# A change to a kernel

A Trainium2 kernel in Tile. Each change is traced through the code before it is run; then its result is given, and at the end why.

## The inputs

From the reference program:

~~~python
D_MODEL = 1024
BATCH = 1
SEQ = 1024
DEPTH = 2
DEC_BATCH = 1
DEC_SEQ = 64
PAST_LEN = 512
CHUNK = 64
N_MIXERS = 2
N_ATTN_LAYERS = (DEPTH + 1) // 2
N_SSM_LAYERS = DEPTH // 2
N_HEADS = 16
N_KV_HEADS = 4
HEAD_DIM = D_MODEL // N_HEADS
Q_PER_KV = N_HEADS // N_KV_HEADS
QKV_DIM = (N_HEADS + 2 * N_KV_HEADS) * HEAD_DIM
ROT_DIM = HEAD_DIM // 4
ROPE_THETA = 500000.0
WINDOW = 128
BAND_CHUNKS = WINDOW // CHUNK
GROUP_SIZE = 16
N_GROUPS = D_MODEL // GROUP_SIZE
STATE_DIM = 64
D_FF = 2816
CONV_WIDTH = 3
NORM_EPS = 1e-6
NEG_INF = -1e30
kernel_name = 'swa_sink_s5_convffn_stream_step'
_drawn_inputs = setup_inputs
def setup_inputs(seed: int = 0) -> dict:
    key = jax.random.key(seed)
    ks = iter(jax.random.split(key, 40))
    f32 = jnp.float32
    def nrm(shape, scale=1.0):
        return jax.random.normal(next(ks), shape, f32) * scale
    na, ns = N_ATTN_LAYERS, N_SSM_LAYERS
    win_rows = min(WINDOW, PAST_LEN)
    lam_im = jnp.pi * jnp.arange(STATE_DIM, dtype=f32)[None, None, :] + nrm((ns, N_GROUPS, STATE_DIM), 0.01)
    return {
        'x_prompt': nrm((BATCH, SEQ, D_MODEL)),
        'x_sample': nrm((DEC_BATCH, DEC_SEQ, D_MODEL)),
        'cache_k': nrm((na, DEC_BATCH, win_rows, N_KV_HEADS, HEAD_DIM)),
        'cache_v': nrm((na, DEC_BATCH, win_rows, N_KV_HEADS, HEAD_DIM)),
        'state_ssm_re': nrm((ns, DEC_BATCH, N_GROUPS, STATE_DIM), 0.5),
        'state_ssm_im': nrm((ns, DEC_BATCH, N_GROUPS, STATE_DIM), 0.5),
        'cache_conv': nrm((DEPTH, DEC_BATCH, CONV_WIDTH - 1, 2 * D_FF)),
        'g_pre_mix': 1.0 + nrm((DEPTH, D_MODEL), 0.05),
        'g_post_mix': 1.0 + nrm((DEPTH, D_MODEL), 0.05),
        'g_pre_ffn': 1.0 + nrm((DEPTH, D_MODEL), 0.05),
        'g_post_ffn': 1.0 + nrm((DEPTH, D_MODEL), 0.05),
        'w_qkv': nrm((na, D_MODEL, QKV_DIM), D_MODEL ** -0.5),
        'b_qkv': nrm((na, QKV_DIM), 0.02),
        'attn_sinks': nrm((na, N_HEADS), 0.5),
        'w_o': nrm((na, D_MODEL, D_MODEL), D_MODEL ** -0.5),
        'b_o': nrm((na, D_MODEL), 0.02),
        'ssm_lam_re': -0.5 + nrm((ns, N_GROUPS, STATE_DIM), 0.01),
        'ssm_lam_im': lam_im,
        'ssm_log_dt': jax.random.uniform(next(ks), (ns, N_GROUPS), f32, math.log(1e-3), math.log(1e-1)),
        'ssm_b_re': nrm((ns, N_GROUPS, STATE_DIM, GROUP_SIZE), (2 * GROUP_SIZE) ** -0.5),
        'ssm_b_im': nrm((ns, N_GROUPS, STATE_DIM, GROUP_SIZE), (2 * GROUP_SIZE) ** -0.5),
        'ssm_c_re': nrm((ns, N_GROUPS, GROUP_SIZE, STATE_DIM), (2 * STATE_DIM) ** -0.5),
        'ssm_c_im': nrm((ns, N_GROUPS, GROUP_SIZE, STATE_DIM), (2 * STATE_DIM) ** -0.5),
        'ssm_d': nrm((ns, D_MODEL)),
        'w_glu': nrm((ns, D_MODEL, 2 * D_MODEL), D_MODEL ** -0.5),
        'b_glu': nrm((ns, 2 * D_MODEL), 0.02),
        'w_up': nrm((DEPTH, D_MODEL, 2 * D_FF), D_MODEL ** -0.5),
        'conv_w': nrm((DEPTH, CONV_WIDTH, 2 * D_FF), CONV_WIDTH ** -0.5),
        'conv_b': nrm((DEPTH, 2 * D_FF), 0.02),
        'w_down': nrm((DEPTH, D_FF, D_MODEL), D_FF ** -0.5),
    }
def setup_inputs(seed=0):
    import zlib
    import numpy as np
    out = dict(_drawn_inputs(seed))
    spreads = {}
    factors = {'attn_sinks': 8.0, 'ssm_lam_re': 15.91, 'b_glu': 3.101}
    for name, (base, spread) in spreads.items():
        noise = np.random.default_rng([zlib.crc32(name.encode()), seed]).standard_normal(out[name].shape)
        drawn = base * np.exp(spread * noise) if base else spread * noise
        out[name] = jnp.asarray(drawn.astype(out[name].dtype))
    for name, factor in factors.items():
        out[name] = (out[name] * factor).astype(out[name].dtype)
    return out
~~~

## The kernel

This version passes the check below. Parts that the changes do not touch are left out, as marked.

~~~python
import math
from contextlib import ExitStack, contextmanager
import concourse.bass as bass
import concourse.tile as tile
from concourse import mybir
from concourse._compat import with_exitstack
F32 = mybir.dt.float32
F32R = mybir.dt.float32r
I32 = mybir.dt.int32
AF = mybir.ActivationFunctionType
ALU = mybir.AluOpType
AX = mybir.AxisListType
P = 128
D = 1024
KD = 8
SEQ, DEC, PAST = 1024, 64, 512
T = SEQ + DEC
BLK = [(0, 384), (384, 384), (768, 320)]
DFF = 2816
KF = DFF // P
MAGIC = 0x5F3759DF
AHEAD = 2
LOW = 1500
HIGH = 0
NC_ = 137
OBC, OCC, OTB = 128, 320, 576
PRM = 852
class Core:
    def __init__(self, ctx, tc, a):
        self.ctx, self.tc, self.nc, self.a = ctx, tc, tc.nc, a
        nc = self.nc
        pool = lambda n, **k: ctx.enter_context(tc.tile_pool(name=n, bufs=1, **k))
        self.ready, self.wsrc = [], [("w_qk", 8), ("w_qk", 9), ("w_v", 0), ("w_v", 1)] + [("w_qk", m) for m in range(KD)]
        self.wsrc += [("w_o", m) for m in range(KD)]
        for i in range(2):
            for c in range(KF // 2 + 1):
                if c < KF // 2:
                    self.wsrc += [("w_up", i, m + e) for m in (2 * c, 2 * c + 1) for e in (0, KF)]
                if c > 0:
                    self.wsrc += [("w_down", i, 2 * c - 2 + e) for e in range(2)]
            if i == 0:
                self.wsrc += [("w_glu", m + e) for m in range(KD) for e in (0, KD)]
        self.const = pool("const")
        self.wts = pool("wts")
        self.blk = pool("blk")
        self.yp = pool("yp")
        self.tmp = pool("tmp")
        self.small = pool("small")
        self.ps = pool("ps", space=bass.MemoryType.PSUM)
        self.dram = pool("dr", space=bass.MemoryType.DRAM)
        jp = self.col_minus_row()
        self.ident = self.const.tile([P, P], F32, name="ident")
        nc.vector.tensor_scalar(self.ident, jp, 0.0, None, op0=ALU.is_equal)
        self.ones = self.const.tile([P, 1], F32, name="ones")
        nc.vector.memset(self.ones, 1.0 / D)
        pp = a["pp"]
        self.pp = self.const.tile([P, pp.shape[1]], F32, name="ppt")
        nc.gpsimd.dma_start(self.pp, pp)
        self.nsnk = self.const.tile([P, 8], F32, name="nsnk")
        nc.vector.tensor_scalar(self.nsnk, self.pp[:, PPO["snk"]:PPO["snk"] + 8], -1.0, None, op0=ALU.mult)
    def col_minus_row(self):
        jp = self.t4([P, P], "jp", I32)
        self.nc.gpsimd.iota(jp, pattern=[[1, P]], base=0, channel_multiplier=-1)
        return jp
    def bt(self, pool, b, name, dt=F32):
        n = BLK[b][1]
        if b < 2:
            return pool.tile([P, KD, n], dt, name=name, tag=pool.name + "A", bufs=4 if pool is self.blk else 2)
        return pool.tile([P, KD, n], dt, name=name, tag=pool.name + "B", bufs=2 if pool is self.blk else 1)
    def t4(self, shape, name, dt=F32):
        return self.tmp.tile(shape, dt, name=name, tag="t4", bufs=5)
    def big(self, shape, name, dt=F32R):
        return self.wts.tile(shape, dt, name=name, tag="big", bufs=6)
    @contextmanager
    def later(self, n):
        p = self.tc.cur_priority
        self.tc.cur_priority = p + n
        yield
        self.tc.cur_priority = p
    @contextmanager
    def boundary(self):
        with self.tc.tile_pool(name="bd", bufs=1) as self.bd:
            yield
    def n2(self, n, name):
        return self.bd.tile([P, 2, n], F32, name=name, bufs=2)
    def pt(self, shape, name):
        return self.prep.tile(shape, F32, name=name, tag="pt", bufs=2)
    def mm_ps(self, name="mm"):
        return self.ps.tile([P, 512], F32, name=name, tag="mm", bufs=5)
    def sm_ps(self, name="sm"):
        return self.ps.tile([P, 512], F32, name=name, tag="sm", bufs=2)
    @staticmethod
    def staged(units, lag=1):
        live = []
        for u in units + [None] * 8:
            if u is not None:
                live.append(u)
            for v in list(reversed(live)):
                if next(v, StopIteration) is StopIteration:
                    live.remove(v)
    @staticmethod
    def tail_order(n, k):
        return [(m, b) for m in range(n - k) for b in range(3)] + [(m, b) for b in range(3) for m in range(n - k, n)]
    def unit(self, src):
        while len(self.wsrc) and len(self.ready) < 1 + AHEAD:
            x = self.wsrc.pop(0)
            self.ready.append((x, self.load_unit(x)))
        x, w = self.ready.pop(0)
        assert x is src or x == src, "order of use"
        return w
    def load_unit(self, src):
        nc = self.nc
        ap = self.a[src[0]]
        for i in src[1:]:
            ap = ap[i]
        raw = self.wts.tile([P, D], F32, name="raw", bufs=2)
        nc.sync.dma_start(raw, ap)
        w = self.big([P, 2, D], "whl")
        nc.scalar.activation(w[:, 0], raw, AF.Copy)
        nc.vector.tensor_sub(w[:, 1], raw, w[:, 0].bitcast(F32))
        return w
    def mm3(self, out, w, sl, xh, xl, start, stop):
        nc = self.nc
        nc.tensor.matmul(out, w[:, 0, sl], xl, start=start, stop=False)
        nc.tensor.matmul(out, w[:, 0, sl], xh, start=False, stop=False)
        nc.tensor.matmul(out, w[:, 1, sl], xh, start=False, stop=stop)
    def rstd(self, src, n, tag, extra=False, bcast=True):
        nc = self.nc
        acc = self.n2(n, tag)
        nc.scalar.activation(acc, src[:, 0:2], AF.Square)
        for q in range(1, 4):
            sq = self.n2(n, tag)
            nc.scalar.activation(sq, src[:, 2 * q:2 * q + 2], AF.Square)
            nc.vector.tensor_add(acc, acc, sq)
        p0 = self.tc.cur_priority
        self.tc.cur_priority = p0 - HIGH
        cuts = [(c, min(c + P, n)) for c in range(0, n, P)] + ([(n - P, n)] if extra else [])
        pr = self.ps.tile([P, 512], F32, name="pr", tag="sp", bufs=1) if tag == "sqa" else self.sm_ps("pr")
        st = pr[:, 384:]
        for i, (c, e) in enumerate(cuts):
            for h in range(2):
                nc.tensor.matmul(st[:e - c, i:i + 1], acc[:, h, c:e], self.ones, start=h == 0, stop=h == 1)
        nt = len(cuts)
        v = self.small.tile([P, 4, 4], F32, name="nv", bufs=2)
        x, hx, r, t = (v[:, i, :nt] for i in range(4))
        if n % P:
            nc.vector.memset(v, 1.0)
            k = n // P
            nc.vector.tensor_scalar(x[:, :k], st[:, :k], 1e-6, None, op0=ALU.add)
            nc.vector.tensor_scalar(x[:n % P, k:k + 1], st[:n % P, k:k + 1], 1e-6, None, op0=ALU.add)
            if extra:
                nc.vector.tensor_scalar(x[:, k + 1:], st[:, k + 1:nt], 1e-6, None, op0=ALU.add)
        else:
            nc.vector.tensor_scalar(x, st[:, :nt], 1e-6, None, op0=ALU.add)
        ri = r.bitcast(I32)
        nc.vector.tensor_scalar(ri, x.bitcast(I32), 1, None, op0=ALU.logical_shift_right)
        nc.vector.tensor_scalar(hx, x, -0.5, None, op0=ALU.mult)
        nc.vector.tensor_scalar(ri, ri, -1.0, float(MAGIC), op0=ALU.mult, op1=ALU.add)
        for _ in range(3):
            nc.vector.tensor_mul(t, r, r)
            nc.vector.tensor_mul(t, t, hx)
            nc.vector.scalar_tensor_tensor(r, t, 1.5, r, op0=ALU.add, op1=ALU.mult)
        for i, (c, e) in enumerate(cuts[:(n + P - 1) // P] if bcast else []):
            w = e - c
            nc.tensor.transpose(pr[:, c:e], r[:w, i:i + 1].to_broadcast([w, P]), self.ident[:w, :w])
        self.tc.cur_priority = p0
        return pr, r
    def pre_norm(self, xt, b, g, rb, extra=False):
        nc = self.nc
        t0, n = BLK[b]
        hh, hl = self.bt(self.blk, b, "hh", F32R), self.bt(self.blk, b, "hl", F32R)
        for k in range(KD):
            gk = g[:, k:k + 1]
            nc.scalar.activation(hh[:, k], xt[:, k], AF.Copy, scale=gk)
            nc.vector.scalar_tensor_tensor(hl[:, k], xt[:, k], gk, hh[:, k].bitcast(F32), op0=ALU.mult, op1=ALU.subtract)
        pr, r = self.rstd(xt, n, "sqb", extra)
        nc.scalar.activation(rb[:, t0:t0 + n], pr[:, :n], AF.Copy)
        return hh, hl, r
    def post_norm(self, y, b, g, xsrc):
        nc = self.nc
        n = BLK[b][1]
        pr, _ = self.rstd(y, n, "sqa")
        for q in range(4):
            xl = self.n2(n, "xl")
            nc.sync.dma_start(xl, xsrc[:, 2 * q:2 * q + 2])
            for k in range(2 * q, 2 * q + 2):
                nc.vector.scalar_tensor_tensor(y[:, k], y[:, k], g[:, k:k + 1], pr[:, :n], op0=ALU.mult, op1=ALU.mult)
            (nc.gpsimd if q % 2 or b < 2 else nc.vector).tensor_add(y[:, 2 * q:2 * q + 2], y[:, 2 * q:2 * q + 2], xl)
    def ffn(self, i, h, rb, after, side=None):
        nc, tc, a = self.nc, self.tc, self.a
        off = PPO
        cw = lambda j, m: self.pp[:, off["cw"] + (i * 3 + j) * 44 + m:off["cw"] + (i * 3 + j) * 44 + m + 1]
        cb = lambda m: self.pp[:, off["cb"] + i * 44 + m:off["cb"] + i * 44 + m + 1]
        y = [None] * 3
        cst = self.small.tile([P, 44, 2, 2], F32, name="cst", bufs=1)
        def up_start(m):
            w = self.unit(("w_up", i, m))
            u = self.t4([P, T + 4], "u")
            nc.vector.memset(u[:, 0:2], 0.0)
            c0 = off["cc"] + (i * 44 + m) * 2
            nc.vector.tensor_copy(u[:, SEQ + 2:SEQ + 4], self.pp[:, c0:c0 + 2])
            return w, u
        def up_block(w, u, b):
            t0, n = BLK[b]
            ps = self.mm_ps()
            for k in range(KD):
                self.mm3(ps[:, :n], w, slice(k * P, (k + 1) * P), h[b][0][:, k], h[b][1][:, k], k == 0, k == KD - 1)
            np_ = min(n, SEQ - t0)
            nc.vector.tensor_mul(u[:, t0 + 2:t0 + 2 + np_], rb[:, t0:t0 + np_], ps[:, :np_])
            if np_ < n:
                nc.vector.tensor_mul(u[:, SEQ + 4:], rb[:, SEQ:], ps[:, np_:n])
        def up_tile(m):
            if m in first:
                w, u = first.pop(m)
            else:
                w, u = up_start(m)
                for b in range(3):
                    up_block(w, u, b)
            nc.vector.tensor_copy(cst[:, m], bass.AP(tensor=u.tensor, offset=u[:, SEQ:SEQ + 2].offset,
                                                     ap=[u.ap[0], [T + 2 - SEQ, 2], [1, 2]]))
            t = self.t4([P, T + 2], "t")
            nc.scalar.activation(t, u[:, 0:T + 2], AF.Identity, bias=cb(m), scale=cw(0, m))
            nc.vector.scalar_tensor_tensor(t, u[:, 1:T + 3], cw(1, m), t, op0=ALU.mult, op1=ALU.add)
            nc.vector.scalar_tensor_tensor(t, u[:, 2:T + 4], cw(2, m), t, op0=ALU.mult, op1=ALU.add)
            return t
        def g_tile(f):
            ta = up_tile(f)
            nc.scalar.activation(ta, ta, AF.Gelu_apprx_tanh)
            tb = up_tile(KF + f)
            nc.vector.tensor_mul(ta[:, :SEQ], ta[:, :SEQ], tb[:, :SEQ])
            nc.vector.tensor_mul(ta[:, SEQ + 2:], ta[:, SEQ + 2:], tb[:, SEQ + 2:])
            gp = self.big([P, 2, T], "g")
            for s, d, n in ((0, 0, SEQ), (SEQ + 2, SEQ, DEC)):
                nc.scalar.activation(gp[:, 0, d:d + n], ta[:, s:s + n], AF.Copy)
                nc.vector.tensor_sub(gp[:, 1, d:d + n], ta[:, s:s + n], gp[:, 0, d:d + n].bitcast(F32))
            return gp
        def down(c, gs, last):
            ws = [self.unit(("w_down", i, 2 * c + k)) for k in range(2)]
            def part(b):
                t0, n = BLK[b]
                if c == 0:
                    y[b] = self.bt(self.yp, b, "y")
                for m in range(KD):
                    ps = self.mm_ps()
                    for k in range(2):
                        self.mm3(ps[:, :n], ws[k], slice(m * P, (m + 1) * P), gs[k][:, 0, t0:t0 + n], gs[k][:, 1, t0:t0 + n],
                                 k == 0, k == 1)
                    if c == 0:
                        nc.scalar.activation(y[b][:, m], ps[:, :n], AF.Copy)
                    else:
                        nc.vector.tensor_add(y[b][:, m], y[b][:, m], ps[:, :n])
                if last:
                    after(b, y[b])
            for b in range(3):
                part(b)
        first = {m: up_start(m) for m in (0, KF, 1)}
        for b in range(3):
            for w, u in first.values():
                up_block(w, u, b)
        prev = None
        for c in range(KF // 2):
            gs = []
            f_ = 2 * c
            for k in range(2):
                gs.append(g_tile(2 * c + k))
                for _ in range(1 if f_ + k < 3 else 2):
                    if side is not None:
                        with self.later(LOW):
                            next(side, None)
            if prev is not None:
                down(c - 1, prev, False)
            prev = gs
        nc.gpsimd.dma_start(a["o_conv"][i], cst.rearrange("p m s j -> p (m s j)"))
        if side is not None:
            for _ in side:
                pass
            self.hd = []
            self.pms = [self.ssm_pm(q) for q in range(6)]
        with self.boundary():
            down(KF // 2 - 1, prev, True)
    def attention(self, h, rb, after):
        nc, tc, a = self.nc, self.tc, self.a
        off = PPO
        with tc.tile_pool(name="at", bufs=1) as ap:
            kT = ap.tile([P, 2, T + P], F32, name="kT")
            vt = ap.tile([P, 10, 2 * P], F32, name="vt")
            cs = self.big([P, 2, T], "cs", F32)
            bv = self.t4([P, 2 * P], "bv")
            nc.gpsimd.dma_start(cs, a["rope"])
            nc.gpsimd.dma_start(bv, a["b_v"].to_broadcast([P, 2 * P]))
            nc.gpsimd.dma_start(kT[:, :, T:], a["cache_k"])
            nc.gpsimd.dma_start(vt[:, 9], a["cache_v"])
            swap = [i + 8 if i < 8 else i - 8 if i < 16 else i for i in range(32)]
            q = [None] * 3
            def rope_tile(m, dst):
                w = self.unit(("w_qk", m))
                for b, (t0, n) in enumerate(BLK):
                    ps = self.mm_ps()
                    for k in range(KD):
                        self.mm3(ps[:, :n], w, slice(k * P, (k + 1) * P), h[b][0][:, k], h[b][1][:, k], k == 0, k == KD - 1)
                    x = self.t4([P, 2, n], "rx")
                    bc = off["bqkv"] + m
                    nc.vector.tensor_mul(x[:, 0], rb[:, t0:t0 + n], ps[:, :n])
                    nc.scalar.activation(x[:, 0], x[:, 0], AF.Identity, bias=self.pp[:, bc:bc + 1])
                    nc.vector.stream_shuffle(x[:, 1], x[:, 0], swap)
                    nc.gpsimd.tensor_mul(x[:, 1], x[:, 1], cs[:, 1, t0:t0 + n])
                    nc.vector.tensor_mul(x[:, 0], x[:, 0], cs[:, 0, t0:t0 + n])
                    nc.vector.tensor_add(dst(b), x[:, 0], x[:, 1])
            for p in range(2):
                rope_tile(8 + p, lambda b: kT[:, p, BLK[b][0]:BLK[b][0] + BLK[b][1]])
            wv = [self.unit(("w_v", i)) for i in range(2)]
            for tt in range(9):
                b = min(tt // 3, 2)
                o = tt * P - BLK[b][0] if tt < 8 else BLK[2][1] - P
                ps = self.mm_ps()
                for k in range(KD):
                    w, s = wv[k // 4], slice((k % 4) * 256, (k % 4) * 256 + 256)
                    hh, hl = h[b][0][:, k, o:o + P], h[b][1][:, k, o:o + P]
                    nc.tensor.matmul(ps[:, :256], hl, w[:, 0, s], start=k == 0, stop=False)
                    nc.tensor.matmul(ps[:, :256], hh, w[:, 0, s], start=False, stop=False)
                    nc.tensor.matmul(ps[:, :256], hh, w[:, 1, s], start=False, stop=k == KD - 1)
                i = tt - 3 * b if tt < 8 else 3
                nc.vector.scalar_tensor_tensor(vt[:, tt], ps[:, :256], h[b][2][:, i:i + 1], bv, op0=ALU.mult, op1=ALU.add)
            for p in range(2):
                nc.gpsimd.dma_start(a["o_kp"][:, p], kT[:, p, SEQ - P:SEQ])
                nc.gpsimd.dma_start(a["o_ks"][:, p, :64], kT[:, p, T + 64:])
                nc.gpsimd.dma_start(a["o_ks"][:, p, 64:], kT[:, p, SEQ:T])
            nc.gpsimd.dma_start(a["o_vp"], vt[:, 7])
            nc.gpsimd.dma_start(a["o_vs"][:64], vt[64:, 9])
            nc.gpsimd.dma_start(a["o_vs"][64:], vt[64:, 8])
            for b in range(3):
                q[b] = self.bt(self.yp, b, "q")
            for m in range(8):
                rope_tile(m, lambda b: q[b][:, m])
            oh = [None] * 3
            def scores(c, p):
                b = min(c // 6, 2)
                t0 = c * 64 - BLK[b][0]
                odd = c == 16 or c % 2 == 1
                nk = 64 * min(c + 1, 3) if c < 16 else 192
                k0 = max(c - 2, 0) * 64 if c < 16 else SEQ
                if c == 16:
                    tiles = [8, 9]
                elif odd:
                    tiles = [(c - 3) // 2, (c - 1) // 2]
                else:
                    tiles = [(c - 2) // 2, c // 2]
                first = 1 if c < 2 else 0
                qb = self.t4([P, 4, 2, 64], "qb")
                nc.gpsimd.memset(qb[:64, :, 1], 0.0)
                nc.gpsimd.memset(qb[64:, :, 0], 0.0)
                nc.vector.tensor_copy(qb[:64, :, 0], q[b][:64, p * 4:p * 4 + 4, t0:t0 + 64])
                nc.vector.tensor_copy(qb[64:, :, 1], q[b][64:, p * 4:p * 4 + 4, t0:t0 + 64])
                bg = self.big([P, 2, D], "ptT", F32)
                pt = bg[:, 0].rearrange("q (j e k) -> q j e k", j=4, e=4)
                tT = bg[:, 1].rearrange("k (i c) -> k i c", i=2)
                if odd:
                    if c != 1:
                        nc.gpsimd.memset(pt[:, :, 0], 0.0)
                    e0 = 4 - nk // 64
                else:
                    nc.gpsimd.memset(pt[:, :, 3], 0.0)
                    e0 = 3 - nk // 64
                s4 = self.small.tile([P, 5, 4], F32, name="s4", bufs=3)
                mx, nm, sm, es, rr = (s4[:, i] for i in range(5))
                sps = []
                for jj in range(2):
                    ps = self.mm_ps("sps")[:, :2 * nk].rearrange("q (j k) -> q j k", j=2)
                    for j in range(2):
                        nc.tensor.matmul(ps[:, j], qb[:, 2 * jj + j].rearrange("d a q -> d (a q)"), kT[:, p, k0:k0 + nk],
                                         start=True, stop=True)
                    nc.vector.tensor_reduce(mx[:, 2 * jj:2 * jj + 2], ps, axis=AX.X, op=ALU.max)
                    sps.append(ps)
                snk = self.pp[:, off["snk"] + p * 4:off["snk"] + p * 4 + 4]
                nc.vector.scalar_tensor_tensor(nm, mx, -0.125, self.nsnk[:, p * 4:p * 4 + 4], op0=ALU.mult, op1=ALU.min)
                nc.vector.tensor_add(es, snk, nm)
                for j in range(4):
                    nc.scalar.activation(pt[:, j, e0:e0 + nk // 64].rearrange("q e k -> q (e k)"), sps[j // 2][:, j % 2], AF.Exp,
                                         bias=nm[:, j:j + 1], scale=0.125, accum_out=sm[:, j:j + 1])
                nc.scalar.activation(es, es, AF.Exp)
                yield
                nc.vector.tensor_add(sm, sm, es)
                nc.vector.reciprocal(rr, sm)
                pv = pt[:, :, e0:e0 + nk // 64].rearrange("q j e k -> q j (e k)")
                nc.vector.tensor_mul(pv, pv, rr[:, :, None].to_broadcast([P, 4, nk]))
                for i in range(first, 2):
                    ps = self.mm_ps("tps")
                    for j in range(4):
                        nc.tensor.transpose(ps[:, j * P:(j + 1) * P], pt[:, j, 2 * i:2 * i + 2].rearrange("q e k -> q (e k)"),
                                            self.ident)
                    if i == 0:
# ... lines 392 to 396 left out
                for e in range(2):
                    for i in range(first, 2):
                        nc.tensor.matmul(po[64 * e:64 * e + 64, :256],
                                         vt[:, tiles[i], (2 * p + e) * 64:(2 * p + e) * 64 + 64],
                                         tT[:, i].rearrange("k (j a q) -> k a j q", j=4, a=2)[:, e], start=i == first, stop=i == 1)
# ... lines 402 to 424 left out
    def ssm_setup(self):
        nc, a = self.nc, self.a
        NG = 64
        self.prm = self.dram.tile([P, NG, PRM], F32, name="prm")
        self.kd = self.dram.tile([NG * 32, 15, 16], F32, name="kd")
        self.sd = self.dram.tile([P, NG, 2, 16], F32, name="sd")
        self.cf = self.const.tile([P, 5, NG], F32, name="cf")
        self.sg = self.const.tile([P, 2], F32, name="sg")
        nc.vector.memset(self.sg[:64, 0:1], -1.0)
        nc.vector.memset(self.sg[64:, 0:1], 1.0)
        nc.vector.memset(self.sg[:64, 1:2], 1.0)
        nc.vector.memset(self.sg[64:, 1:2], -1.0)
    def ssm_small(self):
        nc, a = self.nc, self.a
        V = nc.vector
        NG = 64
        ta = self.prep.tile([P, 4, 2, 138], F32, name="tab").rearrange("p a b c -> p (a b c)")[:, :12 * NG].rearrange("p (a g) -> p a g", a=12)
        tb = self.prep.tile([P, 4, P], F32, name="t2").rearrange("p a b -> p (a b)")[:, :4 * NG].rearrange("p (a g) -> p a g", a=4)
# ... lines 443 to 447 left out
        MUL, ADD, SUB = ALU.mult, ALU.add, ALU.subtract
        def exp(out, x):
            big = 12582912.0 + 127.0
            ts(T1, x, 1.4426950408889634, MUL, big, ADD)
            ts(T2, T1, big, SUB)
            V.scalar_tensor_tensor(T3, T2, -0.693145751953125, x, op0=MUL, op1=ADD)
            V.scalar_tensor_tensor(T3, T2, -1.42860677e-6, T3, op0=MUL, op1=ADD)
            V.tensor_scalar(T1.bitcast(I32), T1.bitcast(I32), 23, None, op0=ALU.logical_shift_left)
            ts(T2, T3, 1.0 / 40320, MUL)
            for k in range(7, 0, -1):
                V.scalar_tensor_tensor(T2, T2, 1.0 / math.factorial(k), T3, op0=ADD, op1=MUL)
            V.scalar_tensor_tensor(out, T2, 1.0, T1, op0=ADD, op1=MUL)
# ... lines 460 to 528 left out
    def ssm_chunk(self, q):
        nc, a = self.nc, self.a
        G, V = nc.gpsimd, nc.vector
# ... lines 532 to 538 left out
        bc = self.prep.tile([P, 4, 160], F32, name="bc", bufs=1)
        pw = self.prep.tile([P, 4, 2, 16], F32, name="pw")
# ... lines 541 to 546 left out
        t2 = self.prep.tile([P, 4, P], F32, name="t2")
# ... lines 548 to 569 left out
        for e in range(4):
            r = slice(32 * e, 32 * e + 32)
            nc.tensor.matmul(kps[r, 0:16], bb[:, e], ca[:, e], start=True, stop=True)
            nc.tensor.matmul(kps[r, 16:P], bb[:, e], v4(pp[:, :, 0])[:, e].rearrange("p i t -> p t i")[:, 0:7], start=True, stop=True)
        kt = self.prep.tile([P, P + 16], F32, name="kt")
        dm = kt[:, P:]
# ... lines 576 to 589 left out
        for e in range(4):
            nc.tensor.transpose(wps[:, e * P:e * P + P], w[:, e], self.ident)
        b3 = self.pt([P, 4, 192], "b3")
        wv = wps.rearrange("p (g n) -> p g n", g=4)
# ... lines 594 to 596 left out
        tab = self.prep.tile([P, 4, 2, 138], F32, name="tab")
# ... lines 598 to 614 left out
    def ssm_toeplitz(self, q):
        nc = self.nc
        tl, tp = self.pt([P, 8, P], "tl"), self.pt([P, 8, P], "tp")
        kd = self.kd
        for s in range(8):
            src = bass.AP(tensor=kd.tensor, offset=kd[8 * q * 32:8 * q * 32 + 1, 7 - s].offset, ap=[[240, 16], [7680, 8], [1, P]])
            dst = tl.rearrange("(j s) g f -> j s g f", s=8)[:, s]
            nc.sync.dma_start(dst, src)
        nc.scalar.activation(tp.rearrange("p g (i t) -> p g i t", i=16), tl.rearrange("p g (t i) -> p g i t", i=16), AF.Copy)
        nc.sync.dma_start(self.prm[:, 8 * q:8 * q + 8, 0:P], tp)
    def ssm_prep(self):
        self.prep_ctx = self.tc.tile_pool(name="prep", bufs=1)
# ... lines 627 to 637 left out
    def ssm_norm(self, xt, b, g):
# ... lines 639 to 642 left out
        hd = self.dram.tile([D, 8, nb], F32, name=f"hd{b}")
# ... lines 644 to 666 left out
        ps = self.sm_ps("rs")
        ex = self.ex
        nt = (n + P - 1) // P
        for i in range(nt):
            w = min(P, n - i * P)
            nc.vector.tensor_scalar(ex[:w, 16 * i:16 * i + w // 8], self.dsel[:w, :w // 8], r[:w, i:i + 1], None, op0=ALU.mult)
            nc.tensor.matmul(ps[:, 16 * i:16 * i + w // 8], self.lsel[:w], ex[:w, 16 * i:16 * i + w // 8], start=True, stop=True)
        if b < 2:
            nc.scalar.activation(self.rs[:, 48 * b:48 * b + 48], ps[:, :48], AF.Copy)
# ... lines 676 to 678 left out
    def ssm_load(self, b):
# ... lines 680 to 682 left out
        for i, ng in enumerate((22, 22, 18, 2)):
            if b == 0:
                if i < 3:
                    u = self.yp.tile([P, ng, NC_], F32, name="U", tag="ypA" if i < 2 else "ypB", bufs=2 if i < 2 else 1)
                else:
                    u = self.sp.tile([P, ng, NC_], F32, name="U3")
# ... lines 689 to 691 left out
            o += ng
            (nc.vector if b == 2 or i % 2 else nc.gpsimd).tensor_mul(u, u, self.rs[:, None, c0:c0 + nb].to_broadcast([P, ng, nb]))
    def ssm_pm(self, q):
        tag, n = (("blkA", 4) if q % 3 < 2 else ("blkB", 2)) if q < 6 else ("big", 6)
        pool = self.blk if q < 6 else self.wts
        pm = pool.tile([P, 2, PRM], F32, name="pm", tag=tag, bufs=n)
        self.nc.sync.dma_start(pm, self.prm[:, 2 * q:2 * q + 2])
        return pm
    def ssm(self, after):
        nc, tc, a = self.nc, self.tc, self.a
        off = PPO
        yd = self.dram.tile([D, 8, NC_], F32, name="yd")
        zh, zl = [None] * 3, [None] * 3
        with tc.tile_pool(name="ss", bufs=1) as sp:
# ... lines 706 to 708 left out
            U = [u[:, g] for u in self.up for g in range(u.shape[1])]
            h0 = sp.tile([P, 64], F32, name="h0")
            nc.gpsimd.dma_start(h0, a["s_h0"])
            fin = sp.tile([P, 2, 64, 2], F32, name="fin")
            ys = [None]
            def batch(q):
# ... lines 715 to 718 left out
                for e in range(2):
                    nc.tensor.matmul(v2(p1)[:, e], pm[:, e, OBC:OBC + P], U[2 * q + e], start=True, stop=True)
                    nc.tensor.matmul(v2(p2)[:, e], pm[:, e, OBC + 64:OBC + 192], U[2 * q + e], start=True, stop=True)
                wk = sp.tile([P, 2, 274], F32, name="wk", bufs=3)
                A, t = v2(wk[:, 0]), v2(wk[:, 1])
# ... lines 724 to 727 left out
                gt = sp.tile([P, 3, 2, 138], F32, name="gt", bufs=3)
# ... lines 729 to 738 left out
                for o in range(2):
                    x = gt[:, 1 + o, :, 128:138]
                    nc.gpsimd.tensor_copy(fin[:, o, 2 * q:2 * q + 2], bass.AP(tensor=x.tensor, offset=x.offset, ap=[x.ap[0], [138, 2], [9, 2]]))
                yield
                p3 = self.sm_ps("p3")
                for e in range(2):
                    nc.tensor.matmul(v2(p3)[:, e], pm[:, e, 0:P], U[2 * q + e], start=True, stop=False)
                    nc.tensor.matmul(v2(p3)[:, e], pm[:, e, OCC:OCC + P], gc[:, e, 0:NC_], start=False, stop=False)
                    nc.tensor.matmul(v2(p3)[:, e], pm[:, e, OCC + P:OCC + 2 * P], gs[:, e, 0:NC_], start=False, stop=True)
                if q % 4 == 0:
                    ys[0] = self.t4([P, 8, NC_], "ys")
# ... lines 750 to 770 left out
            ps = self.sm_ps("fps")
            nc.tensor.matmul(ps[:, :P], perm, fin[:, 1].rearrange("p g s -> p (g s)"), start=True, stop=True)
            fo = sp.tile([P, P], F32, name="fo")
            nc.vector.tensor_add(fo, fin[:, 0].rearrange("p g s -> p (g s)"), ps[:, :P])
# ... lines 775 to 795 left out
PPO = {}
def pp_layout():
    o = 0
    for n, w in (("g", 64), ("snk", 8), ("bqkv", 10), ("bo", 8), ("bglu", 16), ("cw", 2 * 3 * 44), ("cb", 88), ("cc", 176)):
        PPO[n] = o
        o += w
    return o
PPW = pp_layout()
def host_inputs(z):
# ... lines 805 to 840 left out
    cr, ci = (f(z[n])[0].transpose(2, 0, 1) for n in ("ssm_c_re", "ssm_c_im"))
    st = lambda u, v: np.concatenate([u, v], 0)
    dd = np.broadcast_to(f(z["ssm_d"]).reshape(1, 64, 16), (P, 64, 16))
    out["s_bc"] = np.ascontiguousarray(np.concatenate([st(br, bi), st(bi, br), st(cr, ci), st(ci, cr), dd], 2))
    out["s_h0"] = np.ascontiguousarray(np.concatenate([f(z["state_ssm_re"])[0, 0].T, f(z["state_ssm_im"])[0, 0].T], 0))
    out["w_glu"] = unit(f(z["w_glu"])[0])
    out["rope"] = rope.reshape(P, 2, T)
    return out
OUTS = {"o_y": (P, KD, T), "o_conv": (2, P, 176), "o_kp": (P, 2, P), "o_ks": (P, 2, P), "o_vp": (P, 256), "o_vs": (P, 256), "o_st": (P, P)}
def build(tc, a):
    nc = tc.nc
    with ExitStack() as ctx:
# ... lines 853 to 856 left out
        xd = [c.dram.tile([P, KD, T], F32, name=f"x{i}") for i in range(3)]
# ... lines 858 to 869 left out
            def f(b, y):
                c.post_norm(y, b, g(post), xs[b])
                nc.sync.dma_start(xo[b], y)
                if pre == 4:
                    c.ssm_norm(y, b, g(pre))
                elif pre is not None:
                    if b == 0:
                        rb.append(c.t4([P, T], "rb"))
                    nxt[b] = c.pre_norm(y, b, g(pre), rb[0])
# ... lines 879 to 887 left out
def kernel(**inputs):
# ... lines 889 to 893 left out
    a = {k: nc.dram_tensor("in_" + k, v.shape, F32, kind="ExternalInput").ap() for k, v in arr.items()}
    for k, s in OUTS.items():
        a[k] = nc.dram_tensor("out_" + k, s, F32, kind="ExternalOutput").ap()
    with tile.TileContext(nc, schedule_with_timeline_sim=True) as tc:
        build(tc, a)
    r = _run(nc, [{"in_" + k: v for k, v in arr.items()}], core_ids=[0]).results[0]
    y = np.ascontiguousarray(r["out_o_y"].transpose(1, 0, 2).reshape(D, T).T)
    kk = lambda n: np.ascontiguousarray(r[n].transpose(2, 1, 0)).reshape(1, 1, P, 4, 64)
    vv = lambda n: r[n].reshape(1, 1, P, 4, 64)
    st = lambda h, j: np.ascontiguousarray(r["out_o_st"].reshape(2, 64, 64, 2)[h, :, :, j].T)[None, None]
    cv = r["out_o_conv"].reshape(2, P, 44, 2, 2).transpose(3, 0, 4, 2, 1).reshape(2, 2, 1, 2, 5632)
    return (y[None, :SEQ], y[None, SEQ:], kk("out_o_kp"), vv("out_o_vp"), kk("out_o_ks"), vv("out_o_vs"),
            st(0, 0), st(1, 0), st(0, 1), st(1, 1), cv[0], cv[1])
~~~

## The check

Each version is built for the chip and then run in the instruction-level simulator with its race detector on. The run must end, and the outputs must be finite and agree with the reference within bounds. A version can fail by a data race, a semaphore race, a deadlock, NaN or inf, wrong values, a read of memory that it has not written, or a refusal by the build. The simulator fills memory that was never written with NaN and refuses most reads of bytes that still belong to an earlier tile. Tile gives a tile its slot at its first write; tiles of one tag take their slots in the order in which the code first writes them, while other ready work may be reordered; a deadlock over slots is found when the kernel is built.

## Change 1, to the kernel above

~~~diff
--- before.py
+++ after.py
@@ -132,16 +132,16 @@
             sq = self.n2(n, tag)
             nc.scalar.activation(sq, src[:, 2 * q:2 * q + 2], AF.Square)
             nc.vector.tensor_add(acc, acc, sq)
+        nc.vector.tensor_add(acc[:, 0], acc[:, 0], acc[:, 1])
         p0 = self.tc.cur_priority
         self.tc.cur_priority = p0 - HIGH
         cuts = [(c, min(c + P, n)) for c in range(0, n, P)] + ([(n - P, n)] if extra else [])
         pr = self.ps.tile([P, 512], F32, name="pr", tag="sp", bufs=1) if tag == "sqa" else self.sm_ps("pr")
         st = pr[:, 384:]
         for i, (c, e) in enumerate(cuts):
-            for h in range(2):
-                nc.tensor.matmul(st[:e - c, i:i + 1], acc[:, h, c:e], self.ones, start=h == 0, stop=h == 1)
+            nc.tensor.matmul(st[:e - c, i:i + 1], acc[:, 0, c:e], self.ones, start=True, stop=True)
         nt = len(cuts)
-        v = self.small.tile([P, 4, 4], F32, name="nv", bufs=2)
+        v = self.small.tile([P, 4, 4], F32, name="nv" + tag, bufs=1 if tag == "sqa" else 3)
         x, hx, r, t = (v[:, i, :nt] for i in range(4))
         if n % P:
             nc.vector.memset(v, 1.0)
@@ -185,7 +185,7 @@
             nc.sync.dma_start(xl, xsrc[:, 2 * q:2 * q + 2])
             for k in range(2 * q, 2 * q + 2):
                 nc.vector.scalar_tensor_tensor(y[:, k], y[:, k], g[:, k:k + 1], pr[:, :n], op0=ALU.mult, op1=ALU.mult)
-            (nc.gpsimd if q % 2 or b < 2 else nc.vector).tensor_add(y[:, 2 * q:2 * q + 2], y[:, 2 * q:2 * q + 2], xl)
+            (nc.vector if q % 2 else nc.gpsimd).tensor_add(y[:, 2 * q:2 * q + 2], y[:, 2 * q:2 * q + 2], xl)
     def ffn(self, i, h, rb, after, side=None):
         nc, tc, a = self.nc, self.tc, self.a
         off = PPO
~~~

### Trace

1. The diff, hunk by hunk.
- Hunk 1a, `rstd`: adds a VectorE `tensor_add(acc[:, 0], acc[:, 0], acc[:, 1])` on the `bd` tile `acc` [128, 2, n].
- Hunk 1b: two accumulating matmuls per cut become one, `start=True, stop=True`, into `st = pr[:, 384:]` (PSUM tags "sp" and "sm").
- Hunk 1c: `v` in pool `small` goes from tag "nv", bufs=2, to "nvsqa", bufs=1, and "nvsqb", bufs=3.
- Hunk 2, `post_norm`: alters only the engine of the residual add on `y` and `xl`.

2. Hunk 1a. Is the fold the same sum? After the q loop, `acc[:, h]` holds the squares of k = h, h+2, h+4, h+6. The old group summed both halves over 128 partitions against `ones` = 1/1024. The new add sums the halves first; only fp32 rounding order differs. Both halves are written by `nc.scalar.activation(acc, src[:, 0:2], AF.Square)`. The output coincides exactly with the first input; `acc[:, 1]` starts n elements further on, disjoint. Both inputs start at partition 0. The VectorE predecessor `tensor_add(acc, acc, sq)` writes the same tile, a dependency Tile tracks.

3. Hunk 1b, by hand. For n=384 the cuts are (0,128), (128,256), (256,384), writing `pr` columns 384, 385, 386. For n=320 they are (0,128), (128,256), (256,320), plus (192,320) with `extra`, in column 387; cut 2 writes 64 partitions. Does a later `start=True` spoil an earlier column? The Trainium skill, "PSUM — Partial Sum Buffer", states that this flag clears written-bits over the bank, not data. Each column is now complete after one matmul and nothing accumulates afterwards. The reads `x[:n % P, k:k + 1]` cover only partitions 0 to 63 of column 386, the written ones. Operands remain fp32, [128, e-c] against [128, 1].

4. Hunk 1c, "nvsqa" with one slot. `post_norm` does `pr, _ = self.rstd(y, n, "sqa")`, so `r` is dropped. The last readers of `v` are the transposes `r[:w, i:i + 1].to_broadcast([w, P])` inside the same call. The first write of the next block's `v` waits for those transposes, which need only that block's VectorE chain and its `pr`. The "sp" bank already has bufs=1, so consecutive "sqa" calls were serial. No cycle forms.

5. "nvsqb" with three slots. `pre_norm` returns `r`, a view of `v`, and attention reads it late: `h[b][2][:, i:i + 1]`. The index runs tt=0: b=0, i=0; tt=4: b=1, i=1; tt=7: b=2, i=1; tt=8: i=3, the `extra` column. Three blocks keep three `r` alive until that loop. With three slots, blocks 0, 1, 2 each take one without waiting on those reads. The next "sqb" allocation comes from `f(b, y)` after attention's post-norm, downstream of the `vt` writes, so its release is reachable.

6. A count to resolve: the passing code had two "nv" slots, while step 5 counts three live `r`. If the first norm used this tag with bufs=2, block 2's `v` waited for block 0's release, after tt=0 to 2. The `rope_tile(8 + p, ...)` calls read `rb` for block 2, but the tt=0 to 2 work needs only block 0's data, and ready work may be reordered. The count is therefore consistent with a pass. The change removes that wait instead of adding one.

7. Other callers. The `rstd` call in `ssm_norm` and the first norm in `build` are left out. In the printed part of `ssm_norm`, `r[:w, i:i + 1]` is read inside the same call. With tag "sqa" each call's readers finish before the next first write; with "sqb" three slots serve; another tag gets its own three. Every `v` is written under its new name by the `memset` or the `tensor_scalar` into `x` before any read.

8. Space. `v` is 4 x 4 x 4 = 64 bytes per partition. Two slots become four: 128 bytes more, or 192 more again for a third tag. The SBUF total cannot be formed from the printed lines. PSUM stays at 5 + 2 + 1 = 8 banks.

9. Hunk 2. Before: GpSimd for all q when b<2; for b=2, VectorE at q=0, 2. After: GpSimd at q=0, 2 and VectorE at q=1, 3 for every b. Both inputs, `y` from `yp` and `xl` from `bd`, are SBUF fp32 [128, 2, n] starting at partition 0, legal on either engine; `pr` is read only by the VectorE `scalar_tensor_tensor`. On VectorE the add follows the two writes to `y[:, k]` and the DMA into `xl`, both tracked dependencies. `xl` has two slots: the DMAs for q=2 and q=3 each wait for an earlier add, on GpSimd or VectorE, to free one; no add depends on a later DMA. The shared VectorE/GpSimd port blocks the second issuer, a cost in time only.

10. Weighing. No fault follows from the printed lines. The riskiest new access is the single "nvsqa" slot, closed by `pr, _ = self.rstd(y, n, "sqa")`. The remaining risks are an SBUF refusal over 128 bytes and the unseen callers. The forecast is a pass.

Verdict before the run: it passes the check (chance of passing: 88 in 100).

### Result

The version passed the check.

## Why change 1 passed

A near version deadlocked:

~~~text
DeadlockException: Deadlock detected!
Tile nvsqb_191 (needed by I-192, InstTensorScalarPtr from kernel.py::154) is waiting for a slot of tag 'nvsqb' (without tag= or offset=, a tile's tag is its name) of pool 'small' (bufs=1); all of that tag's slots are held by nvsqb_134.
Tile mm_513 (needed by I-514, InstMatmult from kernel.py::319) is waiting for a slot of tag 'mm' (without tag= or offset=, a tile's tag is its name) of pool 'ps' (bufs=5); all of that tag's slots are held by mm_338, mm_370, mm_407, mm_439, mm_471.
[cut]
~~~

From that version to this one:

~~~diff
--- before.py
+++ after.py
@@ -142,5 +142,5 @@
             nc.tensor.matmul(st[:e - c, i:i + 1], acc[:, 0, c:e], self.ones, start=True, stop=True)
         nt = len(cuts)
-        v = self.small.tile([P, 4, 4], F32, name="nv" + tag, bufs=1)
+        v = self.small.tile([P, 4, 4], F32, name="nv" + tag, bufs=1 if tag == "sqa" else 3)
         x, hx, r, t = (v[:, i, :nt] for i in range(4))
         if n % P:
~~~

The weak place is the lifetime of `r`. `pre_norm` returns this view of `v`, and attention reads it late, as `h[b][2][:, i:i + 1]` in the `tt` loop. `bufs=1 if tag == "sqa" else 3` gives each of the three blocks its own "nvsqb" slot. One "nvsqa" slot suffices because `pr, _ = self.rstd(y, n, "sqa")` drops `r`.

The rule comes from the message and the section on the check, not a skill page: a tile waits for a free slot of its tag, and tiles of one tag are first written in code order.

With `bufs=1`, nvsqb_191 (likely block 1: its first writer I-192 is a tensor-scalar, whereas block 2 starts with `memset`) waits on nvsqb_134, likely block 0's, released only after tt=0 to 2. Those trips need an "mm" slot behind six `rope_tile` tiles. mm_513, likely tt=0's, finds all five held. Four holders likely wait for `rb` of blocks 1 and 2, which needs their `v`. mm_407, likely block 0's, would wait for its `rx` in "t4" order. That closes the cycle.

The old "nv" with `bufs=2` likely survived because only block 2 stalled: four "mm" tiles held, one free for tt=0 to 2. "nvsqb" with two slots is not run. The simulator pass settles nothing about the chip.

The trace in hindsight. Step 5 decided it: three live `r`, three slots. Step 3 misnames the read of column 386: `x[:n % P, k:k + 1]` is the output, and the read is `st[:n % P, k:k + 1]`, of the same partitions, so its conclusion stands. Step 6 is false in "the tt=0 to 2 work needs only block 0's data": it also needs the `wv` units and one of five "mm" slots, behind six `rope_tile` tiles in code order, so reordering alone did not save `bufs=2`; likely one spare slot did. Step 10 named "nvsqa" as riskiest; the near version deadlocked on "nvsqb". Steps 5, 6 and 7 rested partly on left-out lines of `build` and `ssm_norm`; the message's "nvsqb" tiles ahead of attention's matmuls support step 6's guess about the first norm's tag. The pass settles both open doubts: the extra 128 bytes fit, and the unseen callers build and run.

To carry over. When a change splits a pool tag or alters its `bufs`, follow every returned view of the tile to its last reader and count how many are live at once. If a tile must wait for a slot, count the slots of the other tags, PSUM included, that stay held before that last reader can run.
